# A change to a kernel

A Trainium2 kernel in Tile. Each change is traced through the code before it is run; then its result is given, and at the end why.

## The inputs

From the reference program:

~~~python
D_MODEL = 2048
BATCH = 1
SEQ = 256
DEPTH = 2
DEC_BATCH = 1
DEC_SEQ = 64
PAST_LEN = 512
CHUNK = 64
N_EVEN = (DEPTH + 1) // 2
N_ODD = DEPTH // 2
MLA_HEADS = 8
Q_RANK = 512
KV_RANK = 512
NOPE_DIM = 128
ROPE_DIM = 64
V_DIM = 128
ROPE_THETA = 10000.0
MLA_SCALE = (NOPE_DIM + ROPE_DIM) ** -0.5
MLA_QBLK = 128
MASK_NEG = -1e30
POOL_WINDOWS = (2, 4, 8, 16)
POOL_GROUPS = len(POOL_WINDOWS)
POOL_WIDTH = D_MODEL - MLA_HEADS * V_DIM
POOL_GROUP_DIM = POOL_WIDTH // POOL_GROUPS
POOL_KEEP = max(POOL_WINDOWS) - 1
IN_EVEN = Q_RANK + KV_RANK + ROPE_DIM + POOL_WIDTH
C_HEADS = 16
HEAD_F = 128
HEAD_I = D_MODEL // C_HEADS
C_FDIM = C_HEADS * HEAD_F
C_IDIM = C_HEADS * HEAD_I
IN_ODD = 2 * C_FDIM + 2 * C_IDIM
HGRN_BLK = 32
F_MIN = 1e-30
D_FF = 5632
CONV_W = 3
EPS = 1e-6
kernel_name = "mla_pool_hgrn2_convffn_stream_step"
F32 = jnp.float32
~~~

The reference program's inputs, by name, type and shape:

~~~text
x_prompt: float32 [1, 256, 2048]
x_sample: float32 [1, 64, 2048]
cache_mla_latent: float32 [1, 1, 512, 512]
cache_mla_krope: float32 [1, 1, 512, 64]
state_pool: float32 [1, 1, 15, 1024]
state_hgrn: float32 [1, 1, 16, 128, 128]
state_ffn_conv: float32 [2, 1, 2, 11264]
g_mix: float32 [2, 2048]
g_ffn: float32 [2, 2048]
g_final: float32 [2048]
w_in_a: float32 [1, 2048, 2112]
g_qa: float32 [1, 512]
w_qb: float32 [1, 512, 1536]
g_kva: float32 [1, 512]
w_uk: float32 [1, 512, 8, 128]
w_uv: float32 [1, 512, 8, 128]
w_pool: float32 [1, 4, 256, 256]
pool_scale: float32 [1, 1024]
w_out_a: float32 [1, 2048, 2048]
w_in_c: float32 [1, 2048, 8192]
lb_param: float32 [1, 2048]
g_onorm: float32 [1, 128]
w_out_c: float32 [1, 2048, 2048]
w_up: float32 [2, 2048, 11264]
conv_w: float32 [2, 3, 11264]
conv_b: float32 [2, 11264]
w_down: float32 [2, 5632, 2048]
~~~

## The kernel

This version passes the check below. Parts that the changes do not touch are left out, as marked.

~~~python
import numpy as np
import concourse.bacc as bacc
import concourse.bass as bass
import concourse.tile as tile
from concourse import mybir
from concourse.bass_utils import run_bass_kernel_spmd
F32 = mybir.dt.float32
F32R = mybir.dt.float32r
U8 = mybir.dt.uint8
AF = mybir.ActivationFunctionType
ALU = mybir.AluOpType
AX = mybir.AxisListType
P = 128
D = 2048
KD = D // P
LP, LS = 256, 64
T = LP + LS
PAST = 512
NKEY = T + PAST
DFF = 5632
MFF = DFF // P
QF = 11
NQ = MFF // QF
HEADS = 8
RD = 64
SCALE = (128 + RD) ** -0.5
CHEADS = 16
EPS = 1e-6
F_MIN = 1e-30
MASKED = -1e30
WINDOWS = (2, 4, 8, 16)
KEEP = 15
SUB = 8
CH = 8
RAW = 4
AHEAD = 3
NTILES = 6160
V_MIX, V_FFN, V_FIN, V_QA, V_KVA, V_PS, V_LB, V_ON, V_CNT, NV = 0, 32, 64, 80, 84, 88, 96, 112, 113, 129
LEVELS = (2, 4, 8, 16, 32, 64)
STACKED = (8, 9)
class Trunk:
    def __init__(self, nc, tc, io):
        self.nc, self.tc, self.io = nc, tc, io
        self.order = []
        self.uid = 0
        self.pending = []
        self.bgs = []
        self.next_hi = self.next_lo = 0
    def name(self, s="t"):
        self.uid += 1
        return f"{s}{self.uid}"
    def psum(self):
        return self.ps.tile([P, 512], F32, tag="ps", name=self.name("ps"))
    def quad(self, dt=F32):
        return self.qp.tile([P, 4, T], dt, tag="q", name=self.name("q"))
    def tmp(self, tag, shape, dt=F32, bufs=2, pool=None):
        return (pool or self.tp).tile(shape, dt, tag=tag, bufs=bufs, name=self.name(tag))
    def load_chunk(self, c):
        if c * CH >= NTILES:
            return
        t = self.wp.tile([P, CH, P], F32, tag="raw", bufs=RAW, name=self.name("raw"))
        self.nc.sync.dma_start(t, self.io["w"][c].rearrange("p (t m) -> p t m", t=CH))
        self.raw[c] = t
    def warm(self, func):
        t = self.cp.tile([P, 1], F32, tag="warm", bufs=1, name=self.name("warm"))
        self.nc.scalar.activation(t, self.eps, func)
    def split_hi(self, s):
        per = CH // SUB
        c, o = s // per, (s % per) * SUB
        hi = self.wp.tile([P, SUB, P], F32R, tag="whi", bufs=AHEAD + 1, name=self.name("whi"))
        self.nc.scalar.copy(hi, self.raw[c][:, o:o + SUB])
        self.whl[s] = [hi, None]
    def split_lo(self, s):
        per = CH // SUB
        c, o = s // per, (s % per) * SUB
        lo = self.wp.tile([P, SUB, P], F32R, tag="wlo", bufs=AHEAD + 1, name=self.name("wlo"))
        self.nc.vector.tensor_tensor(lo, self.raw[c][:, o:o + SUB], self.whl[s][0].bitcast(F32), op=ALU.subtract)
        self.whl[s][1] = lo
        if s in STACKED:
            self.nc.scalar.copy(self.whl[s][0][:, :, RD:], lo[:, :, RD:])
        if o + SUB == CH:
            del self.raw[c]
            self.load_chunk(c + RAW)
    def split_ahead(self, hi, lo):
        last = NTILES // SUB - 1
        while self.next_hi <= min(hi, last):
            self.split_hi(self.next_hi)
            self.next_hi += 1
        while self.next_lo <= min(lo, last):
            self.split_lo(self.next_lo)
            self.next_lo += 1
    def next_w(self, key, k, m):
        n = len(self.order)
        self.order.append((key, k, m))
        s, i = divmod(n, SUB)
        if i == 0:
            self.whl.pop(s - 1, None)
            self.split_ahead(s + AHEAD, s + AHEAD - 1)
        if i == 5:
            self.split_ahead(-1, s + AHEAD)
        hi, lo = self.whl[s]
        self.wpos = hi, lo, i
        return hi[:, i], lo[:, i]
    def next_w2(self, key, k, m):
        self.next_w(key, k, m)
        self.next_w(key, k, m + 1)
        hi, lo, i = self.wpos
        assert i % 2 == 1
        return tuple(t[:, i - 1:i + 1].rearrange("p a m -> p (a m)") for t in (hi, lo))
    def later(self, tiles, fn):
        self.pending.append([tiles, fn])
    def flush(self):
        while self.pending:
            todo, self.pending = self.pending, []
            for _, fn in todo:
                fn()
    def tick(self):
        for e in self.pending:
            e[0] -= 1
        due = [e for e in self.pending if e[0] <= 0]
        if due:
            self.pending = [e for e in self.pending if e[0] > 0]
            for e in due:
                e[1]()
        for e in list(self.bgs):
            e[1] -= 1
            if e[1] <= 0:
                self.step_bg(e)
    def add_bg(self, gen, delay):
        self.bgs.append([gen, delay])
    def step_bg(self, e):
        try:
            e[1] = next(e[0])
        except StopIteration:
            self.bgs.remove(e)
    def drain_bg(self):
        while self.bgs:
            self.step_bg(self.bgs[0])
    def mm(self, acc, key, k, m, xs, first, last):
        wh, wl = self.next_w(key, k, m)
        xh, xl = xs
        t = self.nc.tensor
        t.matmul(acc, wh, xh, start=first, stop=False)
        t.matmul(acc, wh, xl, start=False, stop=False)
        t.matmul(acc, wl, xh, start=False, stop=last)
        self.tick()
    def gemm(self, key, ms, ks, xs, evac, first=1, rest=1, tail=0, on_k=None, before=None):
        groups = [ms[:first]]
        i = first
        while i < len(ms):
            groups.append(ms[i:i + rest])
            i += rest
        for gi, g in enumerate(groups):
            accs = [self.psum()[:, :T] for _ in g]
            if gi == 0 and tail:
                steps = [(j, k) for j in range(len(g)) for k in ks[:-tail]]
                steps += [(j, k) for j in range(len(g)) for k in ks[-tail:]]
            else:
                steps = [(j, k) for k in ks for j in range(len(g))]
            for j, k in steps:
                if gi == 0 and on_k is not None and j == 0:
                    on_k(k)
                self.mm(accs[j], key, k, g[j], xs(k), k == ks[0], k == ks[-1])
            if gi == 0 and before is not None:
                before()
            for j, m in enumerate(g):
                evac(m, accs[j])
    def split_scaled(self, hi, lo, src, g, wait=0):
        self.nc.scalar.activation(hi, src, AF.Copy, scale=g)
        self.soon(wait, lambda: self.nc.vector.scalar_tensor_tensor(
            lo, src, g, hi.bitcast(F32), op0=ALU.mult, op1=ALU.subtract))
    def split_plain(self, hi, lo, src, wait=0):
        self.nc.scalar.copy(hi, src)
        self.soon(wait, lambda: self.nc.vector.tensor_tensor(lo, src, hi.bitcast(F32), op=ALU.subtract))
    def soon(self, wait, fn):
        if wait:
            self.later(wait, fn)
        else:
            fn()
    def new_ssq(self):
        return self.cp.tile([P, T], F32, tag="ssq", bufs=2, name=self.name("ssq"))
    def add_sq(self, ssq, src, first, wait=0):
        nc = self.nc
        if first:
            nc.scalar.activation(ssq, src, AF.Square)
        else:
            sq = self.cp.tile([P, T], F32, tag="sq", bufs=2, name=self.name("sq"))
            nc.scalar.activation(sq, src, AF.Square)
            self.soon(wait, lambda: nc.vector.tensor_add(ssq, ssq, sq))
    def halves(self, src, tag, pool):
        hi, lo = (pool.tile([P, T], F32R, tag=t, bufs=b, name=self.name(t)) for t, b in tag)
        self.split_plain(hi, lo, src)
        return hi, lo
    def sums(self, p, mat, parts):
        for i, x in enumerate(parts):
            self.nc.tensor.matmul(p, mat, x, start=i == 0, stop=i == 1)
    def std(self, parts, n):
        p = self.psum()[:, :T]
        self.sums(p, self.ones_r, parts)
        std = self.cp.tile([P, T], F32, tag="std", bufs=1, name=self.name("std"))
        self.nc.scalar.activation(std, p, AF.Sqrt, bias=self.eps, scale=1.0 / n)
        return std
    def rstd(self, std, tag="rstd", bufs=2, pool=None):
        r = (pool or self.cp).tile([P, T], F32, tag=tag, bufs=bufs, name=self.name(tag))
        self.nc.vector.reciprocal(r, std)
        return r
    def vec(self, i):
        return self.vecs[:, i:i + 1]
    def xt(self, k):
        return self.x[k // 4][:, k % 4]
    def begin_norm(self, gbase):
        self.xh = [self.quad(F32R) for _ in range(4)]
        self.xl = [self.quad(F32R) for _ in range(4)]
        self.ssq = self.new_ssq()
        self.gbase = gbase
    def prep(self, k, wait=2):
        src = self.xt(k)
        self.split_scaled(self.xh[k // 4][:, k % 4], self.xl[k // 4][:, k % 4], src, self.vec(self.gbase + k), wait)
        self.add_sq(self.ssq, src, k == 0, wait)
    def ssq_parts(self, ssq):
        return self.halves(ssq, (("sq", 2), ("sq", 2)), self.cp)
    def end_norm(self):
        parts = self.ssq_parts(self.ssq)
        def end():
            std = self.std(parts, D)
            self.later(3, lambda: setattr(self, "r", self.rstd(std)))
        self.later(4, end)
    def spread(self, held, evac, start, step):
        for i, (m, acc) in enumerate(held):
            self.later(start + step * i, lambda m=m, acc=acc: evac(m, acc))
    def xs(self, k):
        return self.xh[k // 4][:, k % 4], self.xl[k // 4][:, k % 4]
    def add_x(self, m, acc):
        self.nc.vector.tensor_add(self.xt(m), acc, self.xt(m))
    def run(self):
        nc, tc, io = self.nc, self.tc, self.io
        with (
            tc.tile_pool(name="cp", bufs=1) as self.cp,
            tc.tile_pool(name="wp", bufs=1) as self.wp,
            tc.tile_pool(name="qp", bufs=20) as self.qp,
            tc.tile_pool(name="ps", bufs=8, space=bass.MemoryType.PSUM) as self.ps,
        ):
            cp = self.cp
            self.eps = cp.tile([P, 1], F32, name="eps")
            nc.gpsimd.memset(self.eps, EPS)
            self.warm(AF.Sqrt)
            self.vecs = cp.tile([P, NV], F32, name="vecs")
            self.x = [self.quad() for _ in range(4)]
            self.raw, self.whl = {}, {}
            nc.gpsimd.dma_start(self.vecs, io["vecs"])
            self.first = []
            for i in range(2):
                t = self.wp.tile([P, CH, P], F32, tag="raw", bufs=RAW, name=self.name("raw"))
                src = io["w"][0].rearrange("p (t m) -> p t m", t=CH)
                nc.sync.dma_start(t[:, :CH // 2], src[:, i * CH // 2:(i + 1) * CH // 2])
                self.first.append(t)
                nc.sync.dma_start(self.x[0][:, i], io["x"][0, :, i])
            for k in range(2, 4):
                nc.sync.dma_start(self.x[0][:, k], io["x"][0, :, k])
            self.load_chunk(1)
            nc.sync.dma_start(self.x[1], io["x"][1])
            self.load_chunk(2)
            self.mats = cp.tile([P, 5, P], F32, name="mats")
            self.ones, self.ident, self.perm, self.fold, self.fold_perm = (self.mats[:, i] for i in range(5))
            self.layer0()
            self.ffn(0, V_MIX + KD)
            self.layer1()
            self.ffn(1, None)
            self.final()
        assert len(self.order) == NTILES, len(self.order)
    def layer0(self):
        nc, tc, io = self.nc, self.tc, self.io
        with tc.tile_pool(name="l0", bufs=1) as self.tp:
            tp = self.tp
            self.latT = tp.tile([P, 4, NKEY], F32, name="latT")
            self.kpe = tp.tile([P, NKEY], F32, name="kpe")
            self.latn = tp.tile([P, 5, 512], F32, name="latn")
            self.rope = tp.tile([P, 2, T], F32, name="rope")
            self.misc = (
                (self.latT[:, :, T:], io["latT"]),
                (self.kpe[:, T:], io["kpe"]),
                (self.latn[LS:, 0], io["latn"][LS:, 0]), (self.latn[:, 1:], io["latn"][:, 1:]),
            )
            with tc.tile_pool(name="l0a", bufs=1) as self.sp:
                ys = self.project()
                self.flush()
            with tc.tile_pool(name="l0b", bufs=1) as self.sp:
                self.attention(ys)
    def project(self):
        nc, io = self.nc, self.io
        poolst = self.sp.tile([P, 8, KEEP], F32, name="poolst")
        poolout = self.sp.tile([P, 8, 2, KEEP], F32, name="poolout")
        def load_misc():
            for dst, src in (*self.misc, (poolst, io["poolst"])):
                nc.sync.dma_start(dst, src)
        self.later(50, load_misc)
        self.begin_norm(V_MIX)
        hi = self.wp.tile([P, SUB, P], F32R, tag="whi", bufs=AHEAD + 1, name="whi_first")
        lo = self.wp.tile([P, SUB, P], F32R, tag="wlo", bufs=AHEAD + 1, name="wlo_first")
        self.whl[0] = [hi, lo]
        self.next_hi = self.next_lo = 1
        for k in range(2):
            c = slice(k * SUB // 2, (k + 1) * SUB // 2)
            raw = self.first[k][:, :SUB // 2]
            nc.scalar.copy(hi[:, c], raw)
            self.prep(k, 0)
            nc.vector.tensor_tensor(lo[:, c], raw, hi[:, c].bitcast(F32), op=ALU.subtract)
            self.load_chunk(RAW - 1 + k)
            nc.sync.dma_start(self.x[2 + k], io["x"][2 + k])
        nc.sync.dma_start(self.mats, io["mats"])
        nc.sync.dma_start(self.rope, io["rope"])
        self.split_ahead(1, 1)
        self.prep(2, 0)
        self.mats_r = self.tp.tile([P, 3, P], F32R, name="mats_r")
        self.ones_r = self.cp.tile([P, P], F32R, name="ones_r")
        def round_mats():
            nc.scalar.copy(self.ones_r, self.ones)
            nc.scalar.copy(self.mats_r, self.mats[:, 2:])
        self.later(50, round_mats)
        self.perm_r, self.fold_r, self.fold_perm_r = (self.mats_r[:, i] for i in range(3))
        def on_k(k):
            if k + 3 < KD:
                self.prep(k + 3)
        ckv = self.quad()
        st = {}
        def evac_kv(m, acc):
            if m == 0:
                st["ssq"] = self.new_ssq()
            nc.vector.tensor_tensor(ckv[:, m], acc, self.r, op=ALU.mult)
            self.add_sq(st["ssq"], ckv[:, m], m == 0, 2)
        pre = []
        self.gemm("kv", list(range(4)), list(range(KD)), self.xs, lambda m, acc: pre.append((m, acc)), first=4,
                  on_k=on_k)
        self.later(2, self.end_norm)
        self.spread(pre, evac_kv, 12, 4)
        acc = self.psum()[:, :T]
        for k in range(KD):
            w, _ = self.next_w("rope", k, 0)
            assert len(self.order) - 1 - k == STACKED[0] * SUB
            for i, x in enumerate(self.xs(k)):
                nc.tensor.matmul(acc, w, x, start=k == i == 0, stop=k == KD - 1 and i == 1)
            self.tick()
        kr = self.tmp("kr", [P, T], bufs=1)
        nc.vector.tensor_tensor(kr, acc, self.r, op=ALU.mult)
        self.later(4, lambda: self.rotate(kr, [(self.kpe[:, :T], slice(0, P), slice(0, T))], True))
        self.later(14, lambda: nc.gpsimd.dma_start(io["o_kpe"], self.kpe[:RD, :T]))
        def lat_std():
            parts = self.ssq_parts(st["ssq"])
            self.later(4, lambda: st.update(std=self.std(parts, 512)))
        def lat_norm():
            rkv = self.rstd(st["std"], tag="rkv", bufs=1, pool=self.tp)
            for m in range(4):
                nc.vector.scalar_tensor_tensor(
                    self.latT[:, m, :T], ckv[:, m], self.vec(V_KVA + m), rkv, op0=ALU.mult, op1=ALU.mult)
            nc.gpsimd.dma_start(io["o_lat"], self.latT[:, :, :T])
            self.lath, self.latl = self.quad(F32R), self.quad(F32R)
            nc.scalar.copy(self.lath[:, :, :LP], self.latT[:, :, :LP])
            self.later(4, lambda: nc.vector.tensor_tensor(
                self.latl[:, :, :LP], self.latT[:, :, :LP], self.lath[:, :, :LP].bitcast(F32), op=ALU.subtract))
        def lat_tr():
            p = self.psum()
            for m in range(4):
                nc.tensor.transpose(p[:LS, m * P:(m + 1) * P], self.latT[:, m, LP:T], self.ident)
            nc.scalar.copy(self.latn[:LS, 0], p[:LS])
        self.later(16, lat_std)
        self.later(24, lat_norm)
        self.later(48, lat_tr)
        cq = self.quad()
        sq = {}
        def evac_q(m, acc):
            if m == 0:
                sq["ssq"] = self.new_ssq()
                sq["h"], sq["l"] = self.quad(F32R), self.quad(F32R)
            nc.vector.tensor_tensor(cq[:, m], acc, self.r, op=ALU.mult)
            self.add_sq(sq["ssq"], cq[:, m], m == 0, 2)
            self.split_scaled(sq["h"][:, m], sq["l"][:, m], cq[:, m], self.vec(V_QA + m), 2)
        self.gemm("q", list(range(4)), list(range(KD)), self.xs, evac_q)
        def q_std():
            parts = self.ssq_parts(sq["ssq"])
            self.later(4, lambda: sq.update(std=self.std(parts, 512)))
        def q_norm():
            self.rq = self.rstd(sq["std"], tag="rq", bufs=1, pool=self.tp)
        self.later(8, q_std)
        self.later(15, q_norm)
        self.qn = (sq["h"], sq["l"])
        ph = [self.quad(F32R) for _ in range(2)]
        pl = [self.quad(F32R) for _ in range(2)]
        NE = KEEP + LP + KEEP + LS
        def evac_z(m, acc):
            g = m // 2
            w = WINDOWS[g]
            z = self.tmp("z", [P, NE], pool=self.sp)
            nc.gpsimd.memset(z[:, :KEEP], 0.0)
            nc.gpsimd.tensor_copy(z[:, KEEP + LP:2 * KEEP + LP], poolst[:, m])
            nc.vector.tensor_tensor(z[:, KEEP:KEEP + LP], acc[:, :LP], self.r[:, :LP], op=ALU.mult)
            nc.vector.tensor_tensor(z[:, 2 * KEEP + LP:], acc[:, LP:], self.r[:, LP:], op=ALU.mult)
            nc.gpsimd.tensor_copy(poolout[:, m, 0], z[:, LP:LP + KEEP])
            nc.gpsimd.tensor_copy(poolout[:, m, 1], z[:, NE - KEEP:])
            s, h, lo = z, 1, 0
            while h < w:
                n = self.tmp("zs", [P, NE], pool=self.sp)
                nc.vector.tensor_add(n[:, lo + h:], s[:, lo + h:], s[:, lo:NE - h])
                s, lo, h = n, lo + h, 2 * h
            p = self.tmp("p", [P, T], bufs=1, pool=self.sp)
            for a, b, o in ((KEEP, LP, 0), (2 * KEEP + LP, LS, LP)):
                nc.vector.scalar_tensor_tensor(
                    p[:, o:o + b], s[:, a:a + b], 1.0 / w, z[:, a:a + b], op0=ALU.mult, op1=ALU.subtract)
            e = w - 1
            nc.vector.tensor_tensor(p[:, :e], s[:, KEEP:KEEP + e], self.vecs[:, V_CNT:V_CNT + e], op=ALU.mult)
            nc.vector.tensor_tensor(p[:, :e], p[:, :e], z[:, KEEP:KEEP + e], op=ALU.subtract)
            self.split_plain(ph[m // 4][:, m % 4], pl[m // 4][:, m % 4], p, 2)
            if m == 1:
                nc.gpsimd.dma_start(io["o_pool"], poolout)
        self.gemm("z", [6, 7, 4, 5, 2, 3, 0, 1], list(range(KD)), self.xs, evac_z)
        yh = [self.quad(F32R) for _ in range(2)]
        yl = [self.quad(F32R) for _ in range(2)]
        def evac_p(m, acc):
            self.split_scaled(yh[m // 4][:, m % 4], yl[m // 4][:, m % 4], acc, self.vec(V_PS + m))
        for g in reversed(range(4)):
            self.gemm(f"pool{g}", [0, 1], [0, 1],
                      lambda k, g=g: (ph[g // 2][:, (2 * g + k) % 4], pl[g // 2][:, (2 * g + k) % 4]),
                      lambda m, acc, g=g: evac_p(2 * g + m, acc))
        def ys(k):
            k -= 8
            return yh[k // 4][:, k % 4], yl[k // 4][:, k % 4]
        return ys
    def rotate(self, a, outs, fold=False):
        nc = self.nc
        parts = self.halves(a, (("rt1", 1), ("rt2", 1)), self.tp)
        def turn():
            p = self.psum()[:, :T]
            self.sums(p, self.fold_perm_r if fold else self.perm_r, parts)
            src = a
            if fold:
                src = self.psum()[:, :T]
                self.sums(src, self.fold_r, parts)
            t1 = self.tmp("rt1", [P, T], bufs=1)
            t2 = self.tmp("rt2", [P, T], bufs=1)
            nc.vector.tensor_tensor(t1, src, self.rope[:, 0], op=ALU.mult)
            nc.vector.tensor_tensor(t2, p, self.rope[:, 1], op=ALU.mult)
            for dst, rows, cols in outs:
                nc.vector.tensor_add(dst, t1[rows, cols], t2[rows, cols])
        self.later(4, turn)
    def attention(self, yp):
        nc, tc, io = self.nc, self.tc, self.io
        def pool_half(a, b, **kw):
            self.gemm("wo_a", list(range(a, b)), list(reversed(range(8, 16))), yp, self.add_x, **kw)
        pool_half(0, 6, first=2, tail=2)
        bdq = self.quad()
        bd = [bdq.rearrange("p a t -> p (a t)")[:, i * 640:(i + 1) * 640] for i in range(2)]
        nc.gpsimd.memset(bdq, 0.0)
        yh = [self.quad(F32R) for _ in range(2)]
        yl = [self.quad(F32R) for _ in range(2)]
        pt = self.sp.tile([P, 11, P], F32, name="pt")
        pts = pt[:, :5]
        ptp = pt[:, 5:].rearrange("p (h i) q -> p h (i q)", h=2)
        nc.gpsimd.memset(pt[:, 4], 0.0)
        qn = self.qn
        uks = {}
        def load_uk(j):
            uks[j] = self.tmp("ukt", [P, 2, 512], bufs=1, pool=self.sp)
            nc.sync.dma_start(uks[j], io["ukT"][2 * j:2 * j + 2].rearrange("h d r -> d h r"))
        def part_a(j):
            uk = uks.pop(j)
            qq = self.quad()
            qf = qq[:, :2]
            ql = qq[:, 2:].rearrange("p a t -> p (a t)")[:, :512].rearrange("p (r h q) -> p r h q", r=4, h=2)
            kq = self.quad().rearrange("p a t -> p (a t)")
            kn = kq[:, :512].rearrange("p (h k) -> p h k", h=2)
            b = bd[j % 2]
            def evac_n(m, acc):
                nc.vector.tensor_tensor(qf[:, m % 2], acc, self.rq, op=ALU.mult)
            def evac_r(m, acc):
                kr = self.tmp("kr", [P, T], bufs=1)
                nc.vector.tensor_tensor(kr, acc, self.rq, op=ALU.mult)
                outs = []
                for h in range(2):
                    rows = slice(h * 64, (h + 1) * 64)
                    outs.append((b[rows, h * LP:(h + 1) * LP], rows, slice(0, LP)))
                    outs.append((b[rows, 2 * LP + h * LS:2 * LP + (h + 1) * LS], rows, slice(LP, T)))
                self.later(3, lambda: self.rotate(kr, outs))
            xs = lambda k: (qn[0][:, k], qn[1][:, k])
            self.gemm("qb", [2 * j, 2 * j + 1], list(range(4)), xs, evac_n)
            self.gemm("qb", [8 + j], list(range(4)), xs, evac_r)
            for hh in range(2):
                acc = self.psum()[:, :LP]
                for r in range(4):
                    wh, wl = self.next_w(f"kn{2 * j + hh}", r, 0)
                    xh, xl = self.lath[:, r, :LP], self.latl[:, r, :LP]
                    nc.tensor.matmul(acc, wh, xh, start=r == 0, stop=False)
                    nc.tensor.matmul(acc, wh, xl, start=False, stop=False)
                    nc.tensor.matmul(acc, wl, xh, start=False, stop=r == 3)
                    self.tick()
                nc.scalar.copy(kn[:, hh], acc)
                if hh == 0:
                    p = self.psum().rearrange("p (r h q) -> p r h q", r=4, h=2)
                    for r in range(4):
                        for h in range(2):
                            nc.tensor.matmul(p[:, r, h], uk[:, h, r * P:(r + 1) * P], qf[:, h, LP:],
                                             start=True, stop=True)
                    nc.vector.tensor_copy(ql, p)
            return qf, ql, kn, kq[:, 512:].rearrange("p (h k) -> p h k", h=2)
        def part_b(j, qs):
            qf, ql, kn, pp = qs
            b = bd[j % 2]
            pq = self.quad().rearrange("p a t -> p (a t)")[:, :9 * LS]
            st = self.tmp("sm", [P, 5, 8], pool=self.sp)
            finish = lambda: None
            def norm(u, v, out):
                if u == 4:
                    nc.vector.tensor_add(v[:, 4:5], v[:, 4:5], v[:, 5:6])
                nc.vector.reciprocal(v[:, 6:7], v[:, 4:5])
                nc.vector.tensor_scalar_mul(out, out, v[:, 6:7])
# ... lines 514 to 560 left out
        def part_e():
            oq = self.quad(F32R).rearrange("p a t -> p (a t)")[:, :1024].rearrange("p (s c) -> p s c", s=2)
            p = self.psum()
            for r in range(4):
                for kt in range(5):
                    nc.tensor.matmul(p[:, r * P:(r + 1) * P], self.latn[:, kt, r * P:(r + 1) * P],
                                     pts[:, kt], start=kt == 0, stop=kt == 4)
            self.split_plain(oq[:, 0], oq[:, 1], p)
            return oq.rearrange("p s (r c) -> p s r c", r=4)
        def part_f(j, oq):
            accs = [self.psum()[:, :2 * P] for _ in range(3)]
            ws = []
            def three(acc, xh, xl, w, r):
                nc.tensor.matmul(acc, xh, w[0], start=r == 0, stop=False)
                nc.tensor.matmul(acc, xl, w[0], start=False, stop=False)
                nc.tensor.matmul(acc, xh, w[1], start=False, stop=r == 3)
# ... lines 577 to 593 left out
        def part_g(j, v):
            t = self.psum()[:, :P]
            nc.tensor.transpose(t, v[:, 512:640], self.ident)
            for hh in range(2):
                h = 2 * j + hh
                y = self.psum()[:, :LP]
                vh = [v[:, kt * 256 + hh * P:kt * 256 + (hh + 1) * P] for kt in range(2)]
                nc.tensor.matmul(y, vh[0], ptp[:, hh, :LP], start=True, stop=False)
                nc.tensor.matmul(y[:, P:], vh[1], ptp[:, hh, LP:], start=False, stop=True)
                hi, lo = yh[h // 4][:, h % 4], yl[h // 4][:, h % 4]
                self.split_plain(hi[:, LP:], lo[:, LP:], t[:, hh * LS:(hh + 1) * LS])
                self.split_plain(hi[:, :LP], lo[:, :LP], y)
# ... lines 606 to 630 left out
        accs = [self.psum()[:, :T] for _ in range(4)]
# ... lines 632 to 636 left out
        def evac(m, acc):
            self.add_x(m, acc)
            self.prep(m)
# ... lines 640 to 651 left out
    def ffn(self, l, next_g):
        nc, tc, io = self.nc, self.tc, self.io
        with tc.tile_pool(name=f"ffn{l}", bufs=1) as self.tp:
            cw = self.tp.tile([P, 2 * MFF, 6], F32, name=self.name("cw"))
            nc.gpsimd.dma_start(cw, io["conv"][l])
            cs = self.tp.tile([P, 2 * MFF, 2, 2], F32, name=self.name("cs"))
            NE = 4 + T
            held = {}
            def conv(m, acc):
                hx = self.tmp("hx", [P, NE], bufs=4)
                nc.gpsimd.memset(hx[:, 0:2], 0.0)
                nc.gpsimd.tensor_copy(hx[:, 2 + LP:4 + LP], cw[:, m, 4:6])
                nc.vector.tensor_tensor(hx[:, 2:2 + LP], acc[:, :LP], self.r[:, :LP], op=ALU.mult)
                nc.vector.tensor_tensor(hx[:, 4 + LP:], acc[:, LP:], self.r[:, LP:], op=ALU.mult)
                nc.gpsimd.tensor_copy(cs[:, m, 0], hx[:, LP:LP + 2])
                nc.gpsimd.tensor_copy(cs[:, m, 1], hx[:, NE - 2:])
                c = self.tmp("c", [P, NE - 2], bufs=4)
                nc.scalar.activation(c, hx[:, 2:], AF.Identity, bias=cw[:, m, 3:4], scale=cw[:, m, 2:3])
                return hx, c
            def taps(m, hx, c):
                nc.vector.scalar_tensor_tensor(c, hx[:, 1:NE - 1], cw[:, m, 1:2], c, op0=ALU.mult, op1=ALU.add)
                nc.vector.scalar_tensor_tensor(c, hx[:, :NE - 2], cw[:, m, 0:1], c, op0=ALU.mult, op1=ALU.add)
            def evac_up(m, acc):
                hx, c = conv(m, acc)
                def rest_a():
                    taps(m, hx, c)
                    s = self.tmp("sa", [P, NE - 2])
                    nc.scalar.activation(s, c, AF.Silu)
                    held[m] = s
                def rest_b(uh=uh, ul=ul):
                    taps(m, hx, c)
                    s = held.pop(m - MFF)
                    u = self.tmp("u", [P, T])
                    nc.vector.tensor_tensor(u[:, :LP], s[:, :LP], c[:, :LP], op=ALU.mult)
                    nc.vector.tensor_tensor(u[:, LP:], s[:, LP + 2:], c[:, LP + 2:], op=ALU.mult)
                    i = (m - MFF) % QF
                    self.split_plain(uh[i // 4][:, i % 4], ul[i // 4][:, i % 4], u, 2)
# ... lines 689 to 695 left out
                    def hold(m, acc):
                        pre.append((m, acc))
# ... lines 698 to 712 left out
                def evac_down(m, acc):
                    self.add_x(m, acc)
                    if last:
                        if next_g is not None:
                            self.prep(m)
                        else:
                            self.final_tile(m)
# ... lines 720 to 724 left out
    def layer1(self):
        nc, tc, io = self.nc, self.tc, self.io
        with tc.tile_pool(name="l1", bufs=1) as self.tp:
            tp = self.tp
            self.masks = tp.tile([P, 5, 32], U8, name="masks")
# ... lines 730 to 732 left out
            self.vz = tp.tile([P, 2, P], F32, name="vz")
            nc.gpsimd.memset(self.vz, 0.0)
            lbs = tp.tile([P, 4, CHEADS], F32, name="lbs")
# ... lines 736 to 765 left out
                def rest_f():
                    k = d["hk"] = self.tmp("hk", [P, 2 * T], bufs=2)
                    for j in range(2):
                        h, c = 2 * pr + j, slice(j * T, (j + 1) * T)
                        nc.vector.tensor_scalar(s[:, c], s[:, c], oml[:, h:h + 1], lb[:, h:h + 1],
                                                op0=ALU.mult, op1=ALU.add)
                    nc.vector.tensor_scalar_max(t, s, F_MIN)
                    nc.vector.tensor_scalar(k, s, -1.0, 1.0, op0=ALU.mult, op1=ALU.add)
                def rest_qg():
                    nc.vector.tensor_tensor(t, t, s, op=ALU.mult)
# ... lines 776 to 793 left out
            def evac2(m, acc):
                self.add_x(m, acc)
                self.prep(m)
            self.gemm("wo_c", list(range(KD)), list(range(8, 16)), ys, evac2)
            self.flush()
    def hgrn(self, pr, d):
        while self.turn_of < pr:
            yield 1
        yield from self.recur(pr, d)
        self.turn_of = pr + 1
    def recur(self, pr, d):
        nc, io = self.nc, self.io
        NW = 5
# ... lines 807 to 809 left out
        at = self.tmp("at", [P, NW, P], bufs=1)
# ... lines 811 to 813 left out
        def win(t, w):
            return t[:, w * P:(w + 1) * P]
        def five(fn):
            a, b = self.psum(), self.psum()
            for w in (0, 1, 3, 4, 2):
                fn(a[:, w * P:(w + 1) * P] if w < 4 else b[:, :P], w)
            return a.rearrange("p (w c) -> p w c", c=P), b[:, :P].rearrange("p (w c) -> p w c", c=P)
        def block(i, n=32):
            return slice(i * n, (i + 1) * n)
        def level(kk, qq):
            p = self.psum()
            for w in range(NW):
                for g in range(4):
                    nc.tensor.matmul(p[block(g), block(w)], win(kk, w)[:, block(g)], win(qq, w)[:, block(g)],
                                     start=True, stop=True)
            return p[:, :NW * 32].rearrange("p (w c) -> p w c", c=32)
        def cross32(kk, qq):
            p = self.psum()
            for w in range(NW):
                for g in (0, 2):
                    nc.tensor.matmul(p[block(g), block(w)], win(kk, w)[:, block(g)], win(qq, w)[:, block(g + 1)],
                                     start=True, stop=True)
            return p[:, :NW * 32].rearrange("p (w c) -> p w c", c=32)
        def cross64(kk, qq):
            p = self.psum()
            for i in range(2):
                for g in range(4):
                    w = 3 * (g // 2) + i
                    nc.tensor.matmul(p[block(g), block(i, 64)], win(kk, w)[:, block(g % 2)], win(qq, w)[:, 64:],
                                     start=True, stop=True)
            return p[:, :P].rearrange("p (i c) -> p i c", c=64)
        def place(i, p):
            nc.vector.copy_predicated(ad, self.masks[:, i:i + 1].to_broadcast([P, NW, 32]), p)
        def turn(src, name, via):
            dst = self.tmp(name, [P, NW, P], bufs=1)
            tb = self.tmp(via, [P, NW, P], bufs=1)
            nc.vector.transpose(tb.rearrange("p w c -> p (w c)"), src)
            def moves():
                for i in range(4):
                    for g in range(4):
                        h = (g + i) % 4
                        o, t = dst[block(g), :, block(h)], tb[block(h), :, block(g)]
                        if g % 2 or (i % 2 and g):
                            nc.scalar.copy(o, t)
                            yield 1
                        else:
                            nc.gpsimd.tensor_copy(o, t)
            return dst, moves()
        def pairs(t):
            return t.rearrange("p (b two) -> p b two", two=2)
# ... lines 864 to 866 left out
        nc.vector.reciprocal(rf, f2[:, :, 1])
        nc.scalar.copy(pairs(k0)[:, :, 0], k2[:, :, 0])
        yield 2
        nc.vector.tensor_tensor(pairs(k0)[:, :, 1], k2[:, :, 1], rf, op=ALU.mult)
# ... lines 871 to 880 left out
        def factors(hb):
            nonlocal tot
            nb = T // hb
            tv = tot.rearrange("p (b two) -> p b two", two=2)
            tot = self.tmp(f"tot{hb}", [P, nb], bufs=1)
            nc.vector.tensor_tensor(tot, tv[:, :, 0], tv[:, :, 1], op=ALU.mult)
            return tv, (((0, 2), (3, 5)) if hb == 64 else ((0, nb),))
        def scale(hb, tv, ranges, src, dst, half):
            sv, dv = (t.rearrange("p (b two h) -> p b two h", two=2, h=hb) for t in (src, dst))
            for a, b in ranges:
                if dst is not src:
                    nc.scalar.copy(dv[:, a:b, 1 - half], sv[:, a:b, 1 - half])
                nc.vector.tensor_tensor(dv[:, a:b, half], sv[:, a:b, half],
                                        tv[:, a:b, 1 - half:2 - half].to_broadcast([P, b - a, hb]), op=ALU.mult)
        def two(hb, qa, ka, qn, kn, first):
            for p in first:
                p()
                yield 2
            f = factors(hb)
            scale(hb, *f, qa, qa, 1)
            yield 2
            scale(hb, *f, ka, ka, 0)
            yield 2
            f = factors(2 * hb)
            scale(2 * hb, *f, qa, qn, 1)
            yield 2
            scale(2 * hb, *f, ka, kn, 0)
            yield 4
        yield 10
        p0, p1 = level(k0, q), level(k, qb)
        yield 2
        yield from two(2, qb, k, q, kb, [lambda: place(0, p0), lambda: place(1, p1)])
        p0, p1 = level(k, qb), level(kb, q)
        yield 2
        vt, vmoves = turn(d["hv"], "vt", "on")
        for n in two(8, q, kb, qb, k, [lambda: place(2, p0), lambda: place(3, p1)]):
            yield n
            next(vmoves, None)
        p0, p1 = level(kb, q), cross32(k, qb)
        yield 2
        def put32():
            place(4, p0)
            for g in (0, 2):
                nc.scalar.copy(at[block(g), :, block(g + 1)], p1[block(g)])
        put32()
        yield 2
        q = qb
# ... lines 928 to 932 left out
        for g in range(4):
            nc.gpsimd.tensor_copy(at[block(g), :, block(g)], ad[block(g)])
        yield 2
        yield next(vmoves, 2)
# ... lines 937 to 942 left out
        for j in range(2):
            nc.scalar.copy(at[:64, 3 * j:3 * j + 2, 64:], p[block(j, 64)])
        yield from vmoves
        kt, kmoves = turn(k, "kt", "on")
        yield from kmoves
        yield 3
        nc.gpsimd.tensor_copy(self.vz[:LS, 0], vt[:LS, 2])
        nc.gpsimd.tensor_copy(self.vz[LS:, 1], vt[LS:, 2])
        yield 4
        sa, sb = self.psum(), self.psum()
        for j in range(2):
            for i in range(2):
                w = 3 * j + i
                nc.tensor.matmul(sa[:, (2 * i + j) * P:(2 * i + j + 1) * P], kt[:, w], vt[:, w], start=True, stop=True)
        nc.tensor.matmul(sb[:, :2 * P], kt[:, 2], self.vz.rearrange("p j v -> p (j v)"), start=True, stop=True)
        s1 = self.tmp("s1", [P, 2, P], bufs=1)
        so = self.tmp("so", [P, 2, 2, P], bufs=1)
        nc.scalar.copy(s1, sa[:, :2 * P].rearrange("p (j v) -> p j v", v=P))
        yield 2
        for j in range(2):
            nc.vector.scalar_tensor_tensor(so[:, j, 0], s1[:, j], tot[:, 3 * j + 1:3 * j + 2],
                                           sa[:, (2 + j) * P:(3 + j) * P], op0=ALU.mult, op1=ALU.add)
            nc.vector.scalar_tensor_tensor(so[:, j, 1], s0[:, j], ts[:, 4 + j:5 + j],
                                           sb[:, j * P:(j + 1) * P], op0=ALU.mult, op1=ALU.add)
        nc.gpsimd.dma_start(io["o_hgrn"][2 * pr:2 * pr + 2].rearrange("h d a v -> d h a v"), so)
        yield 3
        def out(o, w):
            nc.tensor.matmul(o, at[:, w], vt[:, w], start=True, stop=w in (0, 3))
            if w in (1, 4):
                nc.tensor.matmul(o, win(q, w), s1[:, w // 3], start=False, stop=True)
            if w == 2:
                for j in range(2):
                    nc.tensor.matmul(o[block(j, LS)], q[:, LP + j * LS:LP + (j + 1) * LS], s0[:, j], start=False, stop=True)
        oa, ob = five(out)
        on = self.tmp("on", [P, NW, P], bufs=1)
# ... lines 978 to 981 left out
        nc.vector.reduce_sum(st[:, 0, :NW], on, axis=AX.X)
        nc.scalar.activation(st[:, 1, :NW], st[:, 0, :NW], AF.Sqrt, bias=self.eps, scale=1.0 / P)
        yield 5
        nc.vector.reciprocal(st[:, 2, :NW], st[:, 1, :NW])
# ... lines 986 to 991 left out
        nc.vector.scalar_tensor_tensor(g, y, self.vec(V_ON), g, op0=ALU.mult, op1=ALU.mult)
# ... lines 993 to 997 left out
        for hi, lo, src in parts:
            nc.scalar.copy(hi, src)
        yield 3
        for hi, lo, src in parts:
            nc.vector.tensor_tensor(lo, src, hi.bitcast(F32), op=ALU.subtract)
    def final_tile(self, m):
        src, dst, g = self.xt(m), self.xg[m // 4][:, m % 4], self.vec(V_FIN + m)
        if m < KD - 1:
            self.add_sq(self.ssq, src, m == 0)
            self.nc.scalar.activation(dst, src, AF.Copy, scale=g)
            return
        self.sq_last = self.cp.tile([P, T], F32, tag="sq", bufs=2, name="sq_last")
        self.nc.scalar.activation(self.sq_last, src, AF.Square)
        self.nc.vector.tensor_scalar_mul(dst, src, g)
    def final(self):
        nc, io = self.nc, self.io
# ... lines 1014 to 1016 left out
        banks = {}
        def sum_up(sq, first):
            for (a, n), p in zip(chunks, sums):
                t.matmul(p[:n, :1], sq[:, a:a + n], self.ones[:, :1], start=first, stop=not first)
        def turn(i, c):
            a, n = chunks[c]
            p = banks[i, c] = self.psum()
            for j in range(4):
                t.transpose(p[:n, j * P:(j + 1) * P], self.xg[i][:, j, a:a + n], self.ident)
        rr = self.cp.tile([P, 2, 3], F32, name="rr")
# ... lines 1027 to 1030 left out
        def factor(c):
            (a, n), p = chunks[c], sums[c]
            nc.scalar.activation(rr[:n, 0, c:c + 1], p[:n, :1], AF.Sqrt, bias=self.eps[:n], scale=1.0 / D)
            nc.vector.reciprocal(rr[:n, 1, c:c + 1], rr[:n, 0, c:c + 1])
# ... lines 1035 to 1054 left out
    mats = np.zeros((P, 5, P), np.float32)
# ... lines 1056 to 1065 left out
    rope = np.stack([np.concatenate([c, c, c, c]), np.concatenate([-s, s, -s, s])], axis=1)
# ... lines 1067 to 1073 left out
def columns(v):
    return np.asarray(v, np.float32).reshape(-1, P).T
def kernel(x_prompt, x_sample, cache_mla_latent, cache_mla_krope, state_pool, state_hgrn, state_ffn_conv,
           g_mix, g_ffn, g_final, w_in_a, g_qa, w_qb, g_kva, w_uk, w_uv, w_pool, pool_scale, w_out_a,
           w_in_c, lb_param, g_onorm, w_out_c, w_up, conv_w, conv_b, w_down):
    A = np.asarray
    mats, rope, masks = constants()
# ... lines 1081 to 1103 left out
    vecs = np.concatenate([
        columns(A(g_mix)), columns(A(g_ffn)), columns(g_final), columns(A(g_qa)[0]), columns(A(g_kva)[0]),
        columns(A(pool_scale)[0]), columns(A(lb_param)[0]), columns(A(g_onorm)[0]),
        np.broadcast_to((1.0 / np.arange(1, 17)).astype(np.float32), (P, 16)),
    ], axis=1)
# ... lines 1109 to 1127 left out
    io = {n: nc.dram_tensor(n, a.shape, mybir.dt.from_np(a.dtype), kind="ExternalInput").ap() for n, a in ins.items()}
    io["w"] = nc.dram_tensor("w", (NTILES // CH, P, CH * P), F32, kind="ExternalInput").ap()
    for n, s in outs.items():
        io[n] = nc.dram_tensor(n, s, F32, kind="ExternalOutput").ap()
# ... lines 1132 to 1136 left out
    for n, (key, k, m) in enumerate(trunk.order):
# ... lines 1138 to 1142 left out
    kpe = r["o_kpe"].T
# ... lines 1144 to 1146 left out
    C = np.ascontiguousarray
# ... lines 1148 to 1155 left out
~~~

## The check

Each version is built for the chip and then run in the instruction-level simulator with its race detector on. The run must end, and the outputs must be finite and agree with the reference within bounds. A version can fail by a data race, a semaphore race, a deadlock, NaN or inf, wrong values, a read of memory that it has not written, or a refusal by the build. The simulator fills memory that was never written with NaN and refuses most reads of bytes that still belong to an earlier tile. Tile gives a tile its slot at its first write; tiles of one tag take their slots in the order in which the code first writes them, while other ready work may be reordered; a deadlock over slots is found when the kernel is built.

## Change 1, to the kernel above

~~~diff
--- before.py
+++ after.py
@@ -37,7 +37,7 @@
 NTILES = 6160
 V_MIX, V_FFN, V_FIN, V_QA, V_KVA, V_PS, V_LB, V_ON, V_CNT, NV = 0, 32, 64, 80, 84, 88, 96, 112, 113, 129
 LEVELS = (2, 4, 8, 16, 32, 64)
-STACKED = (8, 9)
+STACKED = (12, 13)
 class Trunk:
     def __init__(self, nc, tc, io):
         self.nc, self.tc, self.io = nc, tc, io
@@ -93,11 +93,12 @@
         n = len(self.order)
         self.order.append((key, k, m))
         s, i = divmod(n, SUB)
+        ahead = min(AHEAD, 1 + s // 2)
         if i == 0:
             self.whl.pop(s - 1, None)
-            self.split_ahead(s + AHEAD, s + AHEAD - 1)
+            self.split_ahead(s + ahead, s + ahead - 1)
         if i == 5:
-            self.split_ahead(-1, s + AHEAD)
+            self.split_ahead(-1, s + ahead)
         hi, lo = self.whl[s]
         self.wpos = hi, lo, i
         return hi[:, i], lo[:, i]
@@ -242,26 +243,31 @@
         ):
             cp = self.cp
             self.eps = cp.tile([P, 1], F32, name="eps")
-            nc.gpsimd.memset(self.eps, EPS)
-            self.warm(AF.Sqrt)
             self.vecs = cp.tile([P, NV], F32, name="vecs")
+            self.mats = cp.tile([P, 5, P], F32, name="mats")
+            self.ones, self.ident, self.perm, self.fold, self.fold_perm = (self.mats[:, i] for i in range(5))
             self.x = [self.quad() for _ in range(4)]
             self.raw, self.whl = {}, {}
-            nc.gpsimd.dma_start(self.vecs, io["vecs"])
-            self.first = []
-            for i in range(2):
-                t = self.wp.tile([P, CH, P], F32, tag="raw", bufs=RAW, name=self.name("raw"))
-                src = io["w"][0].rearrange("p (t m) -> p t m", t=CH)
-                nc.sync.dma_start(t[:, :CH // 2], src[:, i * CH // 2:(i + 1) * CH // 2])
-                self.first.append(t)
-                nc.sync.dma_start(self.x[0][:, i], io["x"][0, :, i])
-            for k in range(2, 4):
-                nc.sync.dma_start(self.x[0][:, k], io["x"][0, :, k])
+            nc.vector.memset(self.mats[:, 0], 0.0)
+            nc.gpsimd.memset(self.eps, EPS)
+            nc.scalar.dma_start(self.xt(0), io["x"][0, :, 0])
+            self.warm(AF.Sqrt)
+            nc.sync.dma_start(self.vecs, io["vecs"])
+            first = self.wp.tile([P, CH, P], F32, tag="raw", bufs=RAW, name=self.name("raw"))
+            self.raw[0] = first
+            src = io["w"][0].rearrange("p (t m) -> p t m", t=CH)
+            for a, b in ((0, 4), (4, 8)):
+                nc.sync.dma_start(first[:, a:b], src[:, a:b])
+            nc.sync.dma_start(self.xt(1), io["x"][0, :, 1])
             self.load_chunk(1)
-            nc.sync.dma_start(self.x[1], io["x"][1])
+            nc.sync.dma_start(self.x[0][:, 2:], io["x"][0, :, 2:])
             self.load_chunk(2)
-            self.mats = cp.tile([P, 5, P], F32, name="mats")
-            self.ones, self.ident, self.perm, self.fold, self.fold_perm = (self.mats[:, i] for i in range(5))
+            nc.sync.dma_start(self.x[1][:, :2], io["x"][1, :, :2])
+            self.load_chunk(3)
+            nc.sync.dma_start(self.x[1][:, 2:], io["x"][1, :, 2:])
+            junk = self.psum()
+            for _ in range(8):
+                nc.tensor.matmul(junk[:, :P], self.mats[:, 0], self.mats[:, 0], start=True, stop=True)
             self.layer0()
             self.ffn(0, V_MIX + KD)
             self.layer1()
@@ -299,18 +305,25 @@
         lo = self.wp.tile([P, SUB, P], F32R, tag="wlo", bufs=AHEAD + 1, name="wlo_first")
         self.whl[0] = [hi, lo]
         self.next_hi = self.next_lo = 1
-        for k in range(2):
-            c = slice(k * SUB // 2, (k + 1) * SUB // 2)
-            raw = self.first[k][:, :SUB // 2]
-            nc.scalar.copy(hi[:, c], raw)
-            self.prep(k, 0)
-            nc.vector.tensor_tensor(lo[:, c], raw, hi[:, c].bitcast(F32), op=ALU.subtract)
-            self.load_chunk(RAW - 1 + k)
-            nc.sync.dma_start(self.x[2 + k], io["x"][2 + k])
-        nc.sync.dma_start(self.mats, io["mats"])
-        nc.sync.dma_start(self.rope, io["rope"])
-        self.split_ahead(1, 1)
-        self.prep(2, 0)
+        raw = self.raw.pop(0)
+        def low(a, b):
+            nc.vector.tensor_tensor(lo[:, a:b], raw[:, a:b], hi[:, a:b].bitcast(F32), op=ALU.subtract)
+        nc.vector.tensor_copy(hi[:, :4], raw[:, :4])
+        self.split_scaled(self.xh[0][:, 0], self.xl[0][:, 0], self.xt(0), self.vec(V_MIX))
+        nc.scalar.copy(hi[:, 4:], raw[:, 4:])
+        self.add_sq(self.ssq, self.xt(0), True)
+        low(0, 4)
+        low(4, 8)
+        self.prep(1, 0)
+        self.load_chunk(RAW)
+        def more(i):
+            nc.sync.dma_start(self.x[i], io["x"][i])
+        def consts():
+            nc.sync.dma_start(self.mats, io["mats"])
+            nc.sync.dma_start(self.rope, io["rope"])
+        self.later(8, lambda: more(2))
+        self.later(16, lambda: more(3))
+        self.later(24, consts)
         self.mats_r = self.tp.tile([P, 3, P], F32R, name="mats_r")
         self.ones_r = self.cp.tile([P, P], F32R, name="ones_r")
         def round_mats():
@@ -318,9 +331,6 @@
             nc.scalar.copy(self.mats_r, self.mats[:, 2:])
         self.later(50, round_mats)
         self.perm_r, self.fold_r, self.fold_perm_r = (self.mats_r[:, i] for i in range(3))
-        def on_k(k):
-            if k + 3 < KD:
-                self.prep(k + 3)
         ckv = self.quad()
         st = {}
         def evac_kv(m, acc):
@@ -328,11 +338,38 @@
                 st["ssq"] = self.new_ssq()
             nc.vector.tensor_tensor(ckv[:, m], acc, self.r, op=ALU.mult)
             self.add_sq(st["ssq"], ckv[:, m], m == 0, 2)
-        pre = []
-        self.gemm("kv", list(range(4)), list(range(KD)), self.xs, lambda m, acc: pre.append((m, acc)), first=4,
-                  on_k=on_k)
+        cq = self.quad()
+        sq = {}
+        def evac_q(m, acc):
+            if m == 0:
+                sq["ssq"] = self.new_ssq()
+                sq["h"], sq["l"] = self.quad(F32R), self.quad(F32R)
+            nc.vector.tensor_tensor(cq[:, m], acc, self.r, op=ALU.mult)
+            self.add_sq(sq["ssq"], cq[:, m], m == 0, 2)
+            self.split_scaled(sq["h"][:, m], sq["l"][:, m], cq[:, m], self.vec(V_QA + m), 2)
+        group = [("kv", m) for m in range(4)] + [("q", m) for m in range(2)]
+        accs = [self.psum()[:, :T] for _ in group]
+        t = nc.tensor
+        for k in range(KD):
+            if k:
+                for (key, m), acc in zip(group, accs):
+                    self.mm(acc, key, k, m, self.xs(k), False, k == KD - 1)
+                if k + 2 < KD:
+                    self.prep(k + 2)
+                continue
+            ws = [self.next_w(key, k, m) for key, m in group]
+            xh, xl = self.xs(k)
+            for acc, (wh, _) in zip(accs, ws):
+                t.matmul(acc, wh, xh, start=True, stop=False)
+            for acc, (wh, _) in zip(accs, ws):
+                t.matmul(acc, wh, xl, start=False, stop=False)
+            for acc, (_, wl) in zip(accs, ws):
+                t.matmul(acc, wl, xh, start=False, stop=False)
+                self.tick()
+            self.prep(2)
         self.later(2, self.end_norm)
-        self.spread(pre, evac_kv, 12, 4)
+        self.spread(list(zip(range(4), accs[:4])), evac_kv, 12, 4)
+        self.spread(list(zip(range(2), accs[4:])), evac_q, 28, 4)
         acc = self.psum()[:, :T]
         for k in range(KD):
             w, _ = self.next_w("rope", k, 0)
@@ -343,7 +380,7 @@
         kr = self.tmp("kr", [P, T], bufs=1)
         nc.vector.tensor_tensor(kr, acc, self.r, op=ALU.mult)
         self.later(4, lambda: self.rotate(kr, [(self.kpe[:, :T], slice(0, P), slice(0, T))], True))
-        self.later(14, lambda: nc.gpsimd.dma_start(io["o_kpe"], self.kpe[:RD, :T]))
+        self.later(28, lambda: nc.gpsimd.dma_start(io["o_kpe"], self.kpe[:RD, :T]))
         def lat_std():
             parts = self.ssq_parts(st["ssq"])
             self.later(4, lambda: st.update(std=self.std(parts, 512)))
@@ -365,23 +402,14 @@
         self.later(16, lat_std)
         self.later(24, lat_norm)
         self.later(48, lat_tr)
-        cq = self.quad()
-        sq = {}
-        def evac_q(m, acc):
-            if m == 0:
-                sq["ssq"] = self.new_ssq()
-                sq["h"], sq["l"] = self.quad(F32R), self.quad(F32R)
-            nc.vector.tensor_tensor(cq[:, m], acc, self.r, op=ALU.mult)
-            self.add_sq(sq["ssq"], cq[:, m], m == 0, 2)
-            self.split_scaled(sq["h"][:, m], sq["l"][:, m], cq[:, m], self.vec(V_QA + m), 2)
-        self.gemm("q", list(range(4)), list(range(KD)), self.xs, evac_q)
+        self.gemm("q", [2, 3], list(range(KD)), self.xs, evac_q)
         def q_std():
             parts = self.ssq_parts(sq["ssq"])
             self.later(4, lambda: sq.update(std=self.std(parts, 512)))
         def q_norm():
             self.rq = self.rstd(sq["std"], tag="rq", bufs=1, pool=self.tp)
-        self.later(8, q_std)
-        self.later(15, q_norm)
+        self.later(20, q_std)
+        self.later(27, q_norm)
         self.qn = (sq["h"], sq["l"])
         ph = [self.quad(F32R) for _ in range(2)]
         pl = [self.quad(F32R) for _ in range(2)]
@@ -440,7 +468,7 @@
             nc.vector.tensor_tensor(t2, p, self.rope[:, 1], op=ALU.mult)
             for dst, rows, cols in outs:
                 nc.vector.tensor_add(dst, t1[rows, cols], t2[rows, cols])
-        self.later(4, turn)
+        self.later(16 if fold else 4, turn)
     def attention(self, yp):
         nc, tc, io = self.nc, self.tc, self.io
         def pool_half(a, b, **kw):
@@ -906,7 +934,7 @@
             yield 2
             scale(2 * hb, *f, ka, kn, 0)
             yield 4
-        yield 10
+        yield 16 if pr == 1 else 10
         p0, p1 = level(k0, q), level(k, qb)
         yield 2
         yield from two(2, qb, k, q, kb, [lambda: place(0, p0), lambda: place(1, p1)])
~~~

### Trace

1. Hunks in order.
 - `STACKED` goes from (8, 9) to (12, 13).
 - `next_w` uses `ahead = min(AHEAD, 1 + s // 2)`; tags `whi`, `wlo`, `raw`.
 - `run`: `mats` is created earlier, a Vector memset clears `mats[:, 0]`, x tile 0 loads on the Activation queue, one `first` raw tile replaces two, chunks 1 to 3 load up front, and eight junk matmuls go into a `ps` tile.
 - `project` start: new split of weight group 0; `more(2)`, `more(3)` and `consts` are deferred by 8, 16 and 24 ticks.
 - `on_k` goes; kv (4) and q (2) share one k loop with six PSUM accumulators.
 - Delays change: `o_kpe` 28, `q_std` 20, `q_norm` 27, folded `turn` 16; `gemm("q", [2, 3])` follows.
 - `recur`: `yield 16 if pr == 1 else 10`.

2. Weight count. The joint loop consumes 6 × 16 = 96 tiles, which is 12 groups of 8. Rope then starts at 96, and `assert len(self.order) - 1 - k == STACKED[0] * SUB` needs 12 × 8 = 96: it holds for every k. Rope's 16 tiles are exactly groups 12 and 13. The remaining q takes 32, so z starts at 144 as before (64 + 16 + 64), and the parity assert in `next_w2` and the `NTILES` assert are unaffected.

3. Split schedule. `next_hi = next_lo = 1`.
 - s=0: ahead 1; hi 1 at i=0, lo 1 at i=5.
 - s=1: hi 2, then lo 2 at i=5.
 - s=2: ahead 2; hi 3, hi 4 and lo 3, then lo 4.
 - s=3: hi 5, lo 5. s=4: ahead 3; hi 6, hi 7, lo 6, then lo 7. From there it is the old cadence.

 Does any group lack its lo half at use? Each lo s+1 is emitted by i=5 of group s, so no. Do four slots suffice? hi 4 reuses hi 0, whose matmuls all precede s=2; hi 7 reuses hi 3, whose readers precede s=4. They do.

4. Raw chunks. Slots hold `first`, 1, 2, 3. `self.load_chunk(RAW)` asks for chunk 4 after both hi copies and both `low` calls read `first`, so its release depends only on earlier instructions. `split_lo(1)` loads 5, `split_lo(2)` loads 6, `split_lo(3)` loads 7. hi 4 at s=2 finds `raw[4]`, and hi 7 at s=4 finds `raw[7]`. No chunk is loaded twice, and `raw.pop(0)` meets `self.raw[0] = first`.

5. Start-up operands. `x[0]` is filled by columns 0, 1 and 2:, and `x[1]` by :2 and 2:, so all columns are covered. `mats[:, 0]` is cleared before the junk matmuls read it as F32; the output is 128 columns of one bank. The later DMA into `mats` is ordered after those reads by Tile's dependency tracking. `tensor_copy(hi[:, :4], raw[:, :4])` is a Vector copy into F32R, and `low` subtracts the actual rounded bits through `bitcast(F32)`, so any rounding difference lands in lo. Vector already writes F32R for lo.

6. Activations. Tile k=0 is split explicitly and its square starts `ssq`; `prep(1, 0)` follows, then `prep(2)` at the end of k=0, and `prep(k + 2)` for k=1 to 13 gives 3 to 15. All 16 are covered. The lo half comes two ticks later, inside k+1, before its read at k+2. x[2] is loaded at tick 8, x[3] at tick 16; `prep(8)` is emitted at the end of k=6 (tick 42) and `prep(12)` at k=10. `consts` at 24 precedes `round_mats` at 50, and `ones_r` is needed after tick 96.

7. PSUM. At k=0 each of six banks gets `start=True` once, and later calls pass `first=False`; only the final wl matmul at k=15 stops. Separate banks avoid the zero-region clearing that the Trainium skill's PSUM page describes. Tiles are junk, six accumulators, rope, which makes eight; the std tile takes junk's slot, whose only accessors are the junk matmuls. By the q m=2 accumulator, kv 0 and kv 1 have been evacuated at ticks 12 and 16. No shortage.

8. Deferred order, counting ticks from the end of the joint loop. `end_norm` 2, std 6, `self.r` 9, evac_kv 12, 16, 20, 24. Rope ends at 16 and `kr` reads `self.r`, which is already set. evac_q(0) 28 creates `sq["ssq"]`, h and l; evac_q(1) 32; evac_q(2) directly after 32; evac_q(3) after 48. `turn` fires at 20 + 16 = 36 and `o_kpe` at 44, after `kpe` is written. lat_std 32, its std 36, lat_norm 40. q_std 68, its std 72, q_norm 75. Each reader follows its writer.

9. Tag `sq` has two slots. At tick 32, evac_q(1) writes tile A with its add deferred to 34, then `lat_std` writes hi and lo, and evac_q(2) writes B. Does lo wait for ever on A? lo needs A's slot, and A's release needs the Vector add emitted later. That add depends on A and `sq["ssq"]` alone, so it is ready work and can be scheduled ahead of lo. B then waits for hi or lo, released by the std matmuls emitted at 36; those need lo, `ones_r` and a PSUM bank, none of which depends on B. The q m=2 bank is freed by the `cq` multiply, before B. There is no cycle.

10. Other slots. `ssq` has two: the third tile, at 28, takes the first, read for the last time at tick 2. `std` has one; uses at 6–9, 36–40 and 72–75 do not overlap. Quads: x, xh, xl 12, ckv, cq, h, l, lath, latl make 18; ckv and cq free before ph and pl add four, giving 20 of 20, with the first ph write after tick 64. `rt1`/`rt2` are reused only after both `sums`.

11. `yield 16 if pr == 1 else 10` delays one background step by six ticks. `while self.turn_of < pr` still serialises the pairs, and `k0`, `q`, `k` are handed over by emission order. Layer1's issue points are left out, so slot timing there cannot be fully traced; the printed lines show no cycle.

12. Weighing: every count, slot and order closes. The riskiest new access is the `sq` slot shared by A, hi, lo and B; it is closed by `nc.vector.tensor_add(ssq, ssq, sq)` depending on nothing that waits for lo. The remaining doubt is the unseen layer1 timing. The forecast is a pass.

Verdict before the run: it passes the check (chance of passing: 85 in 100).

### Result

The version deadlocked.

~~~text
DeadlockException: Deadlock detected!
Tile raw128_803 (needed by I-804, InstDMACopy from kernel.py::62) is waiting for a slot of tag 'raw' of pool 'wp' (bufs=4); all of that tag's slots are held by raw107_698, raw114_739, raw91_625, raw98_657.
Tile sq117_756 (needed by I-758, InstTensorTensor from kernel.py::175) is waiting for a slot of tag 'sq' of pool 'cp' (bufs=2); all of that tag's slots are held by sq115_752, sq116_755.
If the tiles on a line above must be live at the same time, raise bufs= for their tag or give some of them another tag.
  line 1160, in kernel: with tile.TileContext(nc) as tc:
~~~

## Trying a fix

The message says I-758 needs sq117_756 while sq115_752 and sq116_755 hold both `sq` slots. At tick 32 `evac_q(1)` writes sq115 and defers its `tensor_add` to tick 34. `lat_std`, due at the same tick, writes the high half sq116, and its low half sq117 must wait for sq115. The releasing add is emitted behind that Vector subtraction and is not scheduled past it. raw128_803, needed by I-804, likewise waits for Vector splits emitted later. `self.spread(list(zip(range(2), accs[4:])), evac_q, 28, 4)` set it off. A repair must emit the adds of both `evac_q(1)` and `evac_q(2)`, tick 34, before `lat_std`. A delay of 18 would still run it first in that tick's list, so 19 is needed. No other printed use of `sq` collides.

~~~diff
--- before.py
+++ after.py
@@ -400,5 +400,5 @@
                 nc.tensor.transpose(p[:LS, m * P:(m + 1) * P], self.latT[:, m, LP:T], self.ident)
             nc.scalar.copy(self.latn[:LS, 0], p[:LS])
-        self.later(16, lat_std)
+        self.later(19, lat_std)
         self.later(24, lat_norm)
         self.later(48, lat_tr)
~~~

`lat_std` now runs at tick 35, after both adds of tick 34, so both `sq` slots can be freed by instructions already emitted. Its std follows at tick 39, one tick before `lat_norm` reads it at 40. The halves are released by those matmuls before `evac_q(3)` writes `sq` at 48. PSUM has eight banks and the kv and early q accumulators are evacuated by then. The remaining risk is a fault hidden later, above all the six-tick change in the partly printed layer1. Chance of passing: 78 in 100.

The patched version passed the check.

The run confirms that emitting both adds before `lat_std` cures the fault for the check; the patched version was not run on a chip. It gives up three of the four ticks between std and `lat_norm`. "A repair must emit the adds of both" is too strong, and so is "19 is needed": 19 is the smallest later delay that puts `lat_std` after both adds, and a larger `bufs` for `sq` at its printed places is another place to mend, untested. "Vector splits emitted later" holds only against I-758: `split_lo` emits the Vector split that frees a `raw` slot just before its `load_chunk` emits the DMA I-804, so this line of the message follows from the Vector work held up behind I-758. No run tested the six-tick change in `recur` alone.

## Why change 1 failed

The rule comes from the code and the message together: `sq` has two slots, and the Vector add that frees one, emitted after the subtraction that waits for a slot, did not pass it. Before the change, the adds of kv ended by tick 26, and the `evac_q` that followed tick 32 was that of m=0, whose square goes into `ssq` and takes no `sq` tile.

On a chip. The build stops while the instructions are being ordered, so no program exists and nothing reaches a chip.

The trace in hindsight. Step 9 found the right tiles and ticks, then closed the question with "it is ready work and can be scheduled ahead of lo". That other ready work may be reordered is a permission. The step treated it as a guarantee that a later Vector instruction passes an earlier one waiting for a slot. Step 12 rested the pass on the same claim.

The printed code showed the danger: the release stands behind the request on one engine. Step 8 listed 32 for both `evac_q(1)` and `lat_std` without comparing them with the deferred add at 34. In the patched version `lat_std` comes at 35, after that add.

To carry over. When a change moves deferred callbacks that share a small tag, list the tag's first writes and last reads in emission order, and see that each slot's release is emitted before the write that needs it, or at least that it does not stand on one engine behind that write or behind work that waits for that write. Inside `tc.manual_schedule`, as in this kernel, do not count on the scheduler to hoist a later release past a slot-blocked instruction on the same engine.
